# A change to a kernel

A Trainium2 kernel in raw Bass. Each change is traced through the code before it is run; then its result is given, and at the end why.

## The inputs

From the reference program:

~~~python
D_MODEL = 1024
BATCH = 1
SEQ = 1024
DEPTH = 1
MIX_WIDTH = D_MODEL
ATT_WIDTH = MIX_WIDTH // 2
RNN_WIDTH = MIX_WIDTH - ATT_WIDTH
N_ATT_HEADS = 4
ATT_HEAD_DIM = ATT_WIDTH // N_ATT_HEADS
QK_DIM = ATT_HEAD_DIM // 2
N_RNN_BLOCKS = 8
RNN_BLOCK = RNN_WIDTH // N_RNN_BLOCKS
CONV_WIDTH = 4
LRU_C = 8.0
N_GROUPS = 4
EXPERTS_PER_GROUP = 8
N_EXPERTS = N_GROUPS * EXPERTS_PER_GROUP
TOP_K = 2
EXPERT_FF = D_MODEL // 2
Q_BLOCK = 128
MOE_CHUNK = 128
NORM_EPS = 1e-6
HEAD_NORM_EPS = 1e-5
IN_COLS = 3 * ATT_WIDTH + 2 * RNN_WIDTH
kernel_name = 'hymba_diffattn_rglru_hiermoe'
_drawn_inputs = setup_inputs
def setup_inputs(seed: int = 0) -> dict:
    key = jax.random.key(seed)
    ks = jax.random.split(key, 24)
    f32 = jnp.float32
    nrm = lambda k, shape, scale: jax.random.normal(k, shape, f32) * scale
    u = jax.random.uniform(ks[12], (DEPTH, RNN_WIDTH), f32, 0.9, 0.999)
    sa = u ** (1.0 / LRU_C)
    return {
        'x': jax.random.normal(ks[0], (BATCH, SEQ, D_MODEL), f32),
        'mix_norm_w': 1.0 + nrm(ks[1], (DEPTH, D_MODEL), 0.02),
        'w_in': nrm(ks[2], (DEPTH, D_MODEL, IN_COLS), D_MODEL ** -0.5),
        'lambda_q1': nrm(ks[3], (DEPTH, QK_DIM), 0.1),
        'lambda_k1': nrm(ks[4], (DEPTH, QK_DIM), 0.1),
        'lambda_q2': nrm(ks[5], (DEPTH, QK_DIM), 0.1),
        'lambda_k2': nrm(ks[6], (DEPTH, QK_DIM), 0.1),
        'head_norm_w': 1.0 + nrm(ks[7], (DEPTH, ATT_HEAD_DIM), 0.02),
        'conv_w': nrm(ks[8], (DEPTH, CONV_WIDTH, RNN_WIDTH), CONV_WIDTH ** -0.5),
        'conv_b': nrm(ks[9], (DEPTH, RNN_WIDTH), 0.01),
        'w_rgate': nrm(ks[10], (DEPTH, N_RNN_BLOCKS, RNN_BLOCK, RNN_BLOCK), RNN_BLOCK ** -0.5),
        'b_rgate': nrm(ks[11], (DEPTH, RNN_WIDTH), 0.01),
        'w_igate': nrm(ks[13], (DEPTH, N_RNN_BLOCKS, RNN_BLOCK, RNN_BLOCK), RNN_BLOCK ** -0.5),
        'b_igate': nrm(ks[14], (DEPTH, RNN_WIDTH), 0.01),
        'lru_lambda': jnp.log(sa) - jnp.log1p(-sa),
        'w_out': nrm(ks[15], (DEPTH, MIX_WIDTH, D_MODEL), MIX_WIDTH ** -0.5),
        'ffn_norm_w': 1.0 + nrm(ks[16], (DEPTH, D_MODEL), 0.02),
        'w_router_group': nrm(ks[17], (DEPTH, D_MODEL, N_GROUPS), D_MODEL ** -0.5),
        'b_router_group': nrm(ks[18], (DEPTH, N_GROUPS), 0.01),
        'w_router_expert': nrm(ks[19], (DEPTH, D_MODEL, N_EXPERTS), D_MODEL ** -0.5),
        'b_router_expert': nrm(ks[20], (DEPTH, N_EXPERTS), 0.01),
        'w_exp_gate': nrm(ks[21], (DEPTH, N_EXPERTS, D_MODEL, EXPERT_FF), D_MODEL ** -0.5),
        'w_exp_up': nrm(ks[22], (DEPTH, N_EXPERTS, D_MODEL, EXPERT_FF), D_MODEL ** -0.5),
        'w_exp_down': nrm(ks[23], (DEPTH, N_EXPERTS, EXPERT_FF, D_MODEL), EXPERT_FF ** -0.5),
        'final_norm_w': 1.0 + nrm(jax.random.fold_in(key, 99), (D_MODEL,), 0.02),
    }
def setup_inputs(seed=0):
    import zlib
    import numpy as np
    out = dict(_drawn_inputs(seed))
    spreads = {}
    factors = {'lambda_q2': 35.024,
     'b_rgate': 35.199,
     'b_igate': 33.283,
     'b_router_group': 3.235,
     'b_router_expert': 4.45,
     'final_norm_w': 8.156}
    for name, (base, spread) in spreads.items():
        noise = np.random.default_rng([zlib.crc32(name.encode()), seed]).standard_normal(out[name].shape)
        drawn = base * np.exp(spread * noise) if base else spread * noise
        out[name] = __import__('jax').numpy.asarray(drawn.astype(out[name].dtype))
    for name, factor in factors.items():
        out[name] = (out[name] * factor).astype(out[name].dtype)
    return out
~~~

## The kernel

This version passes the check below. Parts that the changes do not touch are left out, as marked.

~~~python
from contextlib import ExitStack
import concourse.bass as bass
from concourse import mybir
P = 128
F32 = mybir.dt.float32
F32R = mybir.dt.float32r
I32 = mybir.dt.int32
U32 = mybir.dt.uint32
ALU = mybir.AluOpType
ACT = mybir.ActivationFunctionType
AX = mybir.AxisListType
SEQ = 1024
D = 1024
KT = D // P
TT = SEQ // P
HALF = 512
HEADS = 4
DH = 128
QK = 64
CT = 4
# ... lines 21 to 23 left out
NG = 4
EPG = 8
NE = NG * EPG
# ... lines 27 to 29 left out
CHUNKS = NE + NX
BIG = 1e30
class Link:
    def __init__(self, eng, sem):
        self.eng, self.sem, self.n, self.i, self.per, self.mark = eng, sem, 0, None, 0, 0
    def loop(self, i, per):
        self.i, self.per, self.mark = i, per, self.n
    def again(self, i):
        assert self.n - self.mark == self.per, (self.n - self.mark, self.per)
        self.n, self.i = self.mark, i
    def end(self, times):
        assert self.n - self.mark == self.per, (self.n - self.mark, self.per)
        self.n, self.i = self.mark + self.per * times, None
# ... lines 43 to 46 left out
def span(start, n):
    return slice(start, start + n) if isinstance(start, int) else bass.ds(start, n)
def split_products(pe, out, lh, ll, rh, rl, start, stop):
# ... lines 50 to 54 left out
    for o, h in zip(out, range(len(out))):
        last = nc_mm(o, ll, rh[h], start=False, stop=stop)
    return last
def project_and_recur(nc, io, persist):
    mixT, qkvT, ident = persist["mixT"], persist["qkvT"], persist["ident"]
    with ExitStack() as ctx:
        sb = lambda name, shape, dt=F32: ctx.enter_context(nc.sbuf_tensor(name, shape, dt))
# ... lines 62 to 75 left out
        ps = [ctx.enter_context(nc.psum_tensor(f"ps_proj{n}", [P, 2, HALF], F32)) for n in range(2)]
        ps_t = [ctx.enter_context(nc.psum_tensor(f"ps_turn{n}", [P, 2, HALF], F32)) for n in range(2)]
# ... lines 78 to 93 left out
        turned = sem("turned")
# ... lines 95 to 155 left out
        def _(act):
# ... lines 157 to 160 left out
            def square(i, c):
                act.wait_ge(x_in[c], i * 16 + 16)
                act.wait_ge(turned, i * 2 + (c + 1))
                link(act.activation(xn_sb[c][:, :], x_sb[c][:, :], ACT.Square,
                                    accum_out=stat[:, 0, bass.ds(i * 2 + c, 1)]))
                act.activation(stat[:, 1, bass.ds(i * 2 + c, 1)], stat[:, 0, bass.ds(i * 2 + c, 1)], ACT.Sqrt,
                               bias=eps[:, 0:1], scale=1.0 / D).then_inc(root_ready, 1)
# ... lines 168 to 187 left out
            def gates(i, c):
# ... lines 189 to 191 left out
                link(act.activation(r_sb[:, :], ps_t[0][:, :, :].rearrange("p a n -> p (a n)"), ACT.Sigmoid,
                                    bias=chan[:, bass.ds(t + 20, 1)]))
                act.activation(i_sb[:, :], ps_t[1][:, :, :].rearrange("p a n -> p (a n)"), ACT.Sigmoid,
                               bias=chan[:, bass.ds(t + 24, 1)]).then_inc(gates_read, 1)
                act.activation(t_sb[:, :], r_sb[:, :], ACT.Tanh, scale=soft[:, 6, bass.ds(t, 1)]).then_inc(tanh_ready, 1)
                act.activation(a_sb[:, :], r_sb[:, :], ACT.Exp, scale=soft[:, 7, bass.ds(t, 1)]).then_inc(tanh_ready, 1)
                act.wait_ge(ratio_ready, t + 1)
                act.activation(t_sb[:, :], t_sb[:, :], ACT.Sqrt).then_inc(sqrt_ready, 1)
                act.activation(mixT[:, bass.ds(t, 1)], mixT[:, bass.ds(t, 1)], ACT.Gelu_apprx_tanh).then_inc(gelu_ready, 1)
# ... lines 201 to 224 left out
        def _(dve):
            link = Link(dve, dve_own)
            dve.sem_inc(x_free, 2)
            dve.sem_inc(w_free, 2)
            dve.sem_inc(lru_done, 1)
# ... lines 230 to 232 left out
            lam = chan[:, 28:32]
# ... lines 234 to 245 left out
            link(dve.scalar_tensor_tensor(out=soft[:, 5, :], in0=soft[:, 5, :], scalar=1.0, in1=soft[:, 3, :],
                                          op0=ALU.add, op1=ALU.mult))
            link(dve.scalar_tensor_tensor(out=soft[:, 5, :], in0=soft[:, 5, :], scalar=2.0, in1=soft[:, 0, :],
                                          op0=ALU.mult, op1=ALU.add))
            link(dve.tensor_scalar(soft[:, 6, :], soft[:, 5, :], 8.0, None, ALU.mult))
            dve.tensor_scalar(soft[:, 7, :], soft[:, 5, :], -8.0, None, ALU.mult).then_inc(soft_ready, 1)
            def scale(i, c):
                dve.wait_ge(root_ready, i * 2 + (c + 1))
                link(dve.reciprocal(stat[:, 2, bass.ds(i * 2 + c, 1)], stat[:, 1, bass.ds(i * 2 + c, 1)]))
# ... lines 255 to 257 left out
                dve.sem_inc(x_free, 1)
                dve.sem_inc(xn_ready, 1)
            def low(i, c):
                dve.wait_ge(hi_out, i * 2 + (c + 1))
                at = bass.ds(i * 2 * P + c * P, P)
                dve.tensor_tensor(hT_lo[:, :, at], ps_t[c][:, :, :].rearrange("p a (k n) -> p (a k) n", n=P),
                                  hT_hi[:, :, at].bitcast(F32), ALU.subtract).then_inc(lo_out, 1)
            dve.wait_ge(norm_w_in, 16)
            with dve.Fori(0, TT // 2) as i:
                link.loop(i, 4)
                scale(i, 0)
                scale(i, 1)
                low(i, 0)
                low(i, 1)
            link.end(TT // 2)
            def split_low(n, c):
                dve.wait_ge(w_hi_ready, n)
                ins = dve.tensor_tensor(w_lo[:, c % 2], w_raw[:, c // 2, :, (c % 2) * P:(c % 2 + 1) * P],
                                        w_hi[:, c % 2].bitcast(F32), ALU.subtract)
                ins.then_inc(w_lo_ready, 1)
                if c % 2 == 1:
                    dve.wait_ge(w_lo_ready, n)
                    dve.sem_inc(w_free, 1)
            def convolve(t):
                x_t = mixT[:, bass.ds(t + 4, 1)].rearrange("p o n -> p (o n)")
                link(dve.tensor_scalar(conv_x[:, :], x_t, chan[:, bass.ds(t + 12, 1)], chan[:, bass.ds(t + 16, 1)],
                                       ALU.mult, ALU.add))
                for back in (1, 2, 3):
                    link(dve.scalar_tensor_tensor(
                        out=conv_x[:, back:], in0=mixT[:, bass.ds(t + 4, 1), 0:SEQ - back].rearrange("p o n -> p (o n)"),
                        scalar=chan[:, bass.ds(t + 4 * (3 - back), 1)],
                        in1=conv_x[:, back:], op0=ALU.mult, op1=ALU.add))
                dve.sem_inc(conv_ready, 1)
            def recur(t):
                dve.wait_ge(tanh_ready, t * 2 + 2)
                link(dve.tensor_tensor(r_sb[:, :], a_sb[:, :], a_sb[:, :], ALU.mult))
                dve.scalar_tensor_tensor(out=t_sb[:, :], in0=r_sb[:, :], scalar=1.0, in1=t_sb[:, :],
                                         op0=ALU.add, op1=ALU.mult).then_inc(ratio_ready, 1)
# ... lines 296 to 298 left out
                link(dve.tensor_tensor_scan(r_sb[:, :], a_sb[:, :], i_sb[:, :], 0.0, ALU.mult, ALU.add))
                dve.wait_ge(gelu_ready, t + 1)
                gate = mixT[:, bass.ds(t, 1)].rearrange("p o n -> p (o n)")
                dve.tensor_tensor(gate, gate, r_sb[:, :], ALU.mult).then_inc(lru_done, 1)
            split_low(1, 0)
            with dve.Fori(0, 2) as i:
                for c in range(4):
                    split_low(i * 4 + (c + 2), (c + 1) % 4)
            with dve.Fori(0, 2) as i:
                link.loop(i, 2 * 8)
# ... lines 309 to 316 left out
            link.end(2)
# ... lines 318 to 320 left out
        def _(pe):
            for free, n in ((turned, 2), (lo_out, 2), (proj_done, 2), (proj_out, 2), (gates_done, 1), (gates_read, 1)):
                pe.sem_inc(free, n)
            pe.wait_ge(rows_in, 80)
            pe.wait_ge(consts, 1)
            pe.transpose(ps[0][:, 0, 0:32], rows[:, :], ident[0:32, 0:32]).then_inc(chan_t, 1)
            def turn(i, c):
                pe.wait_ge(xn_ready, i * 2 + (c + 1))
                pe.wait_ge(lo_out, i * 2 + (c + 1))
                for k in range(KT):
                    last = pe.transpose(ps_t[c][:, k // 4, (k % 4) * P:(k % 4 + 1) * P],
                                        xn_sb[c][:, k * P:(k + 1) * P], ident[:, :])
                last.then_inc(turned, 1)
            with pe.Fori(0, TT // 2) as i:
# ... lines 335 to 337 left out
            def tile(n, c):
                pe.wait_ge(w_lo_ready, n)
                pe.wait_ge(proj_out, n)
                for k in range(KT):
                    last = split_products(pe, [ps[c % 2][:, h, :] for h in range(2)],
# ... lines 343 to 346 left out
                last.then_inc(proj_done, 1)
            def gates(t):
# ... lines 349 to 351 left out
                for g in range(2):
                    for h in range(2):
                        last = pe.matmul(ps_t[g][:, h, :], gate_cur[:, g, :], conv_x[:, h * HALF:(h + 1) * HALF],
                                         start=True, stop=True)
                last.then_inc(gates_done, 1)
            with pe.Fori(0, 2) as i:
                for c in range(4):
                    tile(i * 4 + (c + 1), c)
            with pe.Fori(0, 2) as i:
                for c in range(4):
                    tile(i * 4 + (c + 9), c)
                    if c % 2 == 0:
                        gates(i * 2 + c // 2)
            for c in range(4):
                tile(17 + c, c)
def attend(nc, io, persist):
    mixT, qkvT, ident, head_ss = (persist[n] for n in ("mixT", "qkvT", "ident", "head_ss"))
    with ExitStack() as ctx:
        sb = lambda name, shape, dt=F32: ctx.enter_context(nc.sbuf_tensor(name, shape, dt))
        sem = lambda name: ctx.enter_context(nc.semaphore(name))
        q_parts = sb("q_parts", [P, 2, SEQ], F32R)
        k_parts = sb("k_parts", [P, 2, SEQ], F32R)
# ... lines 374 to 382 stand in the diff
        lam = sb("lam", [P, 8])
        row_max = sb("row_max", [P, TT, 2])
        neg_max = sb("neg_max", [P, TT, 2])
        row_sum = sb("row_sum", [P, TT, 2])
        inv_sum = sb("inv_sum", [P, TT, 2])
        coef = sb("coef", [P, TT])
        ps_s = [ctx.enter_context(nc.psum_tensor(f"ps_s{c}", [P, SEQ], F32)) for c in range(2)]
        ps_t = ctx.enter_context(nc.psum_tensor("ps_t", [P, SEQ], F32))
        ps_o = [ctx.enter_context(nc.psum_tensor(f"ps_o{n}", [P, HALF], F32)) for n in range(2)]
        lam_loaded = sem("lam_loaded")
        lam_sums = sem("lam_sums")
        lam_exp = sem("lam_exp")
        pool_own = sem("pool_own")
        bias_ready = sem("bias_ready")
        v_ready = sem("v_ready")
        qk_high = sem("qk_high")
        qk_split = sem("qk_split")
        qk_in = [sem(f"qk_in{n}") for n in range(3)]
        scores_done = sem("scores_done")
        scores_read = sem("scores_read")
        max_ready = sem("max_ready")
        exp_done = sem("exp_done")
        att_ready = sem("att_ready")
        turned = sem("turned")
        turned_out = sem("turned_out")
        pv_done = sem("pv_done")
        out_scaled = sem("out_scaled")
        out_squared = sem("out_squared")
        dve_own = sem("dve_own2")
        dve_seen = sem("dve_seen")
        block = ctx.enter_context(nc.Block("attend"))
        loads = [(0, TT // 2, slice(HALF, SEQ), True, True), (1, TT - 1, slice(P, HALF), False, True),
                 (1, TT, slice(0, P), False, True), (2, TT, slice(0, HALF), True, False)]
# ... lines 416 to 425 stand in the diff
        def _(sp):
            for n, name in enumerate(("lambda_q1", "lambda_k1", "lambda_q2", "lambda_k2")):
                sp.dma_start(lam_in[:, n, :], io[name][0].partition_broadcast(P)).then_inc(lam_loaded, 16)
            def arrange(n, cols, want_q, want_k):
                for c in range(2):
                    src = slice(QK * c, QK * c + QK)
                    for row in range(2):
                        dst = slice(QK * row, QK * row + QK)
                        if want_k:
                            sp.dma_start(kk[dst, :, c, cols].bitcast(F32), k_parts[src, :, cols].bitcast(F32)
                                         ).then_inc(qk_in[n], 16)
                        if want_q:
                            sp.dma_start(qq[dst, c, cols].bitcast(F32), q_parts[src, row, cols].bitcast(F32)
                                         ).then_inc(qk_in[n], 16)
            sp.wait_ge(qk_split, 2)
            arrange(0, slice(0, SEQ), True, True)
            with sp.Fori(1, HEADS) as h:
                sp.wait_ge(qk_split, h * 2 + 2)
                for n, used, cols, want_q, want_k in loads:
                    sp.wait_ge(scores_done, h * TT + (used - TT))
                    arrange(n, cols, want_q, want_k)
        @block.gpsimd
        def _(pool):
            pool.iota(bias8[:, :], [[8, SEQ]], base=-8 * (SEQ - P), channel_multiplier=-8,
                      allow_small_or_imprecise_dtypes=True).then_inc(pool_own, 1)
            pool.wait_ge(pool_own, 1)
            pool.affine_select(out=bias8[:, :], in_=bias8[:, :], compare_op=ALU.is_ge, fill=-BIG,
                               base=SEQ - P, pattern=[[-1, SEQ]], channel_multiplier=1).then_inc(pool_own, 1)
            pool.wait_ge(pool_own, 2)
            with pool.Fori(0, HEADS) as h:
                pool.wait_ge(scores_read, h * TT + 1)
                pool.sem_inc(pool_own, 1)
                pool.tensor_scalar(bias8[:, :], bias8[:, :], 2.0 ** (-8.0 / HEADS), 1.0,
                                   ALU.mult, ALU.mult).then_inc(bias_ready, 1)
                pool.tensor_copy(vT[:, :], tile(qkvT, h + 8)).then_inc(v_ready, 1)
        @block.scalar
        def _(act):
            act.wait_ge(lam_sums, 2)
            act.activation(lam[:, 2:4], lam[:, 0:2], ACT.Exp).then_inc(lam_exp, 1)
# ... lines 465 to 499 stand in the diff
            dve.sem_inc(scores_read, 1)
            dve.wait_ge(lam_loaded, 64)
            for n in range(2):
                dve.tensor_tensor_reduce(lam_in[:, 2 * n, :], lam_in[:, 2 * n, :], lam_in[:, 2 * n + 1, :], 1.0, 0.0,
                                         ALU.mult, ALU.add, lam[:, n:n + 1]).then_inc(lam_sums, 1)
            dve.wait_ge(lam_exp, 1)
            link(dve.tensor_tensor(lam[:, 4:5], lam[:, 3:4], lam[:, 2:3], ALU.subtract))
            link(dve.tensor_scalar(lam[:, 5:6], lam[:, 4:5], -LAM_INIT, None, ALU.add))
            def split(h):
# ... lines 509 to 554 stand in the diff
                pe.sem_inc(free, n)
            for n in range(1, 3):
                pe.sem_inc(qk_in[n], 16 * dmas[n])
            def scores(h, s):
                if s == 0:
                    for n in range(2):
                        pe.wait_ge(qk_in[n], h * (16 * dmas[n]) + 16 * dmas[n])
                if s == TT // 2:
                    pe.wait_ge(qk_in[2], h * (16 * dmas[2]) + 16 * dmas[2])
                pe.wait_ge(scores_read, h * TT + (s + 1))
                qt = slice(tile_of[s] * P, tile_of[s] * P + P)
                for c in range(2):
                    for part in range(2):
                        for lo in range(0, width[s], HALF):
                            cols = slice(lo, min(lo + HALF, width[s]))
# ... lines 570 to 601 stand in the diff
def tile_steps(eng, emit, link=None, per=0):
    for b in (-1, 0, 1):
        emit(0, b)
    with eng.Fori(0, 2) as i:
        if link:
            link.loop(i, per)
        emit(i, 2)
        emit(i, 3)
    if link:
        link.end(2)
    for b in (6, 7, 8, 9):
        emit(0, b)
def need(eng, sem, value):
    if not isinstance(value, int) or value > 0:
        eng.wait_ge(sem, value)
def mix_out(nc, io, persist):
    mixT, ident, head_ss, logits = (persist[n] for n in ("mixT", "ident", "head_ss", "logits"))
    with ExitStack() as ctx:
        sb = lambda name, shape, dt=F32: ctx.enter_context(nc.sbuf_tensor(name, shape, dt))
# ... lines 621 to 626 left out
        heads_n = sb("heads_n", [P, 2, HEADS * DH])
# ... lines 628 to 632 left out
        head_w = sb("head_w", [P, DH])
        head_r = sb("head_r", [P, HEADS * TT])
# ... lines 635 to 638 left out
        ps_c = [ctx.enter_context(nc.psum_tensor(f"ps_c{n}", [P, HALF], F32)) for n in range(2)]
        ps_y = [ctx.enter_context(nc.psum_tensor(f"ps_y{n}", [P, D], F32)) for n in range(2)]
        ps_h = ctx.enter_context(nc.psum_tensor("ps_h", [P, D], F32))
# ... lines 642 to 668 left out
        def _(sp):
# ... lines 670 to 678 left out
            def emit(a, b):
                if at := stage(a, b, -1):
                    n, half, par = at
                    need(sp, x2_ready, n - 1)
                    sp.dma_start(x_sb[:, par], io["x"][0][span(n * P, P), :]).then_inc(x_in[par], 16)
                if at := stage(a, b, 1):
                    n, half, par = at
                    sp.wait_ge(x2_ready, n + 1)
                    sp.dma_start(persist["x2_d"][span(n * P, P), :], x2_sb[:, par]).then_inc(x2_out[par], 16)
                    sp.wait_ge(hn_ready, n + 1)
                    for copy in range(2):
                        sp.dma_start(persist["hn_d"][copy][span(n * P, P), :], hn_sb[:, par]).then_inc(hn_out[par], 16)
            tile_steps(sp, emit)
# ... lines 692 to 699 left out
        def _(act):
            link = Link(act, act_own)
            act.wait_ge(eps_set, 2)
            act.activation(head_r[:, :], head_ss[:, :], ACT.Sqrt, bias=eps[:, 0:1], scale=1.0 / DH).then_inc(head_root, 1)
            def emit(a, b):
                if at := stage(a, b, -1):
                    n, half, par = at
                    need(act, y_done, n - 1)
                    act.wait_ge(c_turned, n + 1)
                    act.activation(c_hi[:, par, 0:4], ps_c[par][:, :].rearrange("p (k n) -> p k n", n=P),
                                   ACT.Copy).then_inc(c_high, 1)
                    act.activation(c_hi[:, par, 4:8], mixT[:, 0:4, span(n * P, P)], ACT.Copy).then_inc(c_high, 1)
                if isinstance(a, int) and b == -1:
                    for k in k_order:
                        for n, (lo, hi) in enumerate(wout_loads):
                            if k == lo:
                                act.wait_ge(wout_in[n], 16)
                        act.activation(wout_hi[:, k], wout_raw[:, k], ACT.Copy).then_inc(wout_high, 1)
                if at := stage(a, b, 0):
                    n, half, par = at
                    act.wait_ge(x2_ready, n + 1)
                    need(act, hn_out[par], half * 32)
                    need(act, hn_turned, n - 1)
                    link(act.activation(hn_sb[:, par], x2_sb[:, par], ACT.Square, accum_out=stat[:, 0, span(n, 1)]))
                    act.activation(stat[:, 1, span(n, 1)], stat[:, 0, span(n, 1)], ACT.Sqrt, bias=eps[:, 1:2],
                                   scale=1.0 / D).then_inc(root_ready, 1)
                if at := stage(a, b, 1):
                    n, half, par = at
                    act.wait_ge(hn_turned, n + 1)
                    act.wait_ge(routed, n)
                    act.activation(hnT[:, par], ps_h[:, :].rearrange("p (k n) -> p k n", n=P), ACT.Copy).then_inc(hnT_ready, 1)
            tile_steps(act, emit, link, 2)
        @block.vector
        def _(dve):
            link = Link(dve, dve_own)
            dve.sem_inc(logits_ready, 1)
            dve.sem_inc(routed, 1)
# ... lines 737 to 740 left out
            def emit(a, b):
                if at := stage(a, b, -1):
                    n, half, par = at
                    need(dve, c_turned, n - 1)
                    for h in range(HEADS):
                        ins = dve.scalar_tensor_tensor(out=heads_n[:, par, h * DH:(h + 1) * DH],
# ... lines 747 to 749 left out
                    ins.then_inc(heads_ready, 1)
# ... lines 751 to 760 left out
                if at := stage(a, b, 0):
# ... lines 762 to 765 left out
                    dve.tensor_tensor(x2_sb[:, par], ps_y[par][:, :], x_sb[:, par], ALU.add).then_inc(x2_ready, 1)
# ... lines 767 to 770 left out
                if at := stage(a, b, 2):
                    n, half, par = at
                    dve.wait_ge(routed, n + 2)
                    dve.tensor_tensor(logits[:, span(n, 1)].rearrange("p o n -> p (o n)"), ps_c[par][:, 0:NG + NE],
                                      b_rt[:, :], ALU.add).then_inc(logits_ready, 1)
            tile_steps(dve, emit, link, 2)
        @block.tensor
        def _(pe):
            def mix(n, par, js):
                for j in js:
# ... lines 781 to 783 left out
                    mm = split_products(pe, [ps_y[par][:, h * HALF:(h + 1) * HALF] for h in range(2)],
# ... lines 785 to 789 left out
            def emit(a, b):
                own = stage(a, b, 0)
                if own:
                    pe.wait_ge(c_split, own[0] + 1)
                    need(pe, x2_ready, own[0] - 1)
                    mix(own[0], own[2], range(KT // 2))
                if at := stage(a, b, -1):
                    n, half, par = at
                    pe.wait_ge(heads_ready, n + 1)
                    need(pe, c_split, n - 1)
                    need(pe, logits_ready, n - 2)
                    for h in range(HEADS):
                        mm = pe.transpose(ps_c[par][:, h * DH:(h + 1) * DH], heads_n[:, par, h * DH:(h + 1) * DH], ident[:, :])
                    mm.then_inc(c_turned, 1)
                if at := stage(a, b, 2):
                    n, half, par = at
                    pe.wait_ge(hnT_ready, n + 1)
                    if isinstance(n, int):
                        need(pe, logits_ready, n)
                    for k in range(KT):
                        mm = pe.matmul(ps_c[par][:, 0:NG + NE], hnT[:, par, k], w_rt[:, k], start=k == 0, stop=k == KT - 1)
                    mm.then_inc(routed, 1)
                if own:
                    mix(own[0], own[2], range(KT // 2, KT)).then_inc(y_done, 1)
                if at := stage(a, b, 1):
                    n, half, par = at
                    pe.wait_ge(hn_ready, n + 1)
                    need(pe, hnT_ready, n)
                    for k in range(KT):
                        mm = pe.transpose(ps_h[:, k * P:(k + 1) * P], hn_sb[:, par, k * P:(k + 1) * P], ident[:, :])
                    mm.then_inc(hn_turned, 1)
# ... lines 821 to 824 left out
    if isinstance(s, int) and s in (0, NE):
# ... lines 826 to 855 left out
def route(nc, io, persist):
    logits, gates, extra = (persist[n] for n in ("logits", "gates", "extra"))
    with ExitStack() as ctx:
        sb = lambda name, shape, dt=F32: ctx.enter_context(nc.sbuf_tensor(name, shape, dt))
# ... lines 860 to 879 left out
        before = sb("before", [P, NX, NE])
# ... lines 881 to 895 left out
        ps = ctx.enter_context(nc.psum_tensor("ps_pos", [P, HALF], F32))
        ps_e = ctx.enter_context(nc.psum_tensor("ps_entry", [P, HALF], F32))
# ... lines 898 to 1012 left out
        def _(pe):
# ... lines 1014 to 1019 left out
            for n in range(2 * TT):
                mm = pe.matmul(ps_e[:, 0:CHUNKS], at_place[:, n, :], in_chunk[:, n, :], start=n == 0, stop=n == 2 * TT - 1)
# ... lines 1022 to 1024 left out
def experts(nc, io, persist):
    ident, extra = persist["ident"], persist["extra"]
# ... lines 1027 to 1029 left out
    with ExitStack() as ctx:
        sb = lambda name, shape, dt=F32: ctx.enter_context(nc.sbuf_tensor(name, shape, dt))
# ... lines 1032 to 1045 left out
        ps_y = ctx.enter_context(nc.psum_tensor("ps_y5", [P, 2, HALF], F32))
        ps_t = ctx.enter_context(nc.psum_tensor("ps_t5", [P, 2, HALF], F32))
# ... lines 1048 to 1085 left out
        def turn_x(pe, q, par):
            for k in range(KT):
                mm = pe.transpose(ps_t[:, k // 4, (k % 4) * P:(k % 4 + 1) * P], x_sb[:, par, k * P:(k + 1) * P], ident[:, :])
# ... lines 1089 to 1101 left out
        def turn_h(pe, q, n):
            pe.wait_ge(q.h_ready, n + 1)
            for f in range(FT):
                mm = pe.transpose(ps_t[:, 0, f * P:(f + 1) * P], h_sb[:, f * P:(f + 1) * P], ident[:, :])
# ... lines 1106 to 1137 left out
        def _(sp):
            def emit(s, half, par):
                if has(s, -2):
                    sp.wait_ge(m.split_low, unit_number(s, KT))
                    load_gate_up(sp, io, persist, m, s + 2, par)
                if has(s, 2):
                    await_y(sp, m, half - 1, par)
                if has(s, -1) and not (isinstance(s, int) and s == 0):
                    sp.wait_ge(m.split_low, unit_number(s, UNITS))
                    load_down(sp, io, persist, m, s + 1, 1 - par)
                if isinstance(s, int) and s == NE - 1:
                    sp.wait_ge(m.split_low, unit_number(s, KT))
                    sp.dma_start(x2_all(persist), persist["x2_d"].rearrange("(t p) n -> p t n", p=P)
                                 ).then_inc(persist["x2_in"], 16)
# ... lines 1152 to 1180 left out
        def _(act):
            def emit(s, half, par):
                for u in range(UNITS):
                    if u == 1 and has(s):
                        x_high(act, m, s, par)
                    if u == 1 and has(s, 1):
                        act.wait_ge(m.units_done, unit_number(s - 1, KT))
                        need(act, m.h_ready, s - 1)
                        silu(act, m, 1 - par)
                    if u == KT + 1 and has(s, 1):
                        h_high(act, m, s - 1)
                    if u < KT and has(s):
                        if u == 0:
                            act.wait_ge(m.gu_in[par], half * 32 + 32)
                        high(act, m, unit_number(s, u), slot(s, u), u, par)
                    if u >= KT and has(s, 1):
                        if u == KT:
                            act.wait_ge(m.d_in[1 - par], (half + par) * 16)
                        high(act, m, unit_number(s, u), slot(s, u), u, 1 - par)
# ... lines 1200 to 1214 left out
        def _(dve):
# ... lines 1216 to 1220 left out
            def emit(s, half, par):
                for u in range(UNITS):
                    if u == 1 and has(s):
                        x_low(dve, m, s, par)
                    if u == 1 and has(s, 1):
                        hidden(dve, m, s - 1, 1 - par)
                    if u == 5 and has(s, 2):
                        take(s - 2, par)
                    if u == KT + 1 and has(s, 1):
                        h_low(dve, m, s - 1)
                    if (u < KT and has(s)) or (u >= KT and has(s, 1)):
                        low(dve, m, unit_number(s, u), slot(s, u), u, par if u < KT else 1 - par)
# ... lines 1233 to 1247 left out
        def _(pe):
# ... lines 1249 to 1253 left out
            def emit(s, half, par):
                if isinstance(s, int) and s == 0:
                    turn_next(0, 0, 0)
                for u in range(KT):
                    if u == KT // 2 and has(s, 1):
                        turn_h(pe, m, s - 1)
                    if has(s):
                        if u == 0:
                            pe.wait_ge(m.x_ready, s + 1)
                            need(pe, m.h_ready, s - 1)
                        products(pe, m, unit_number(s, u), slot(s, u), gate_up[par], x_hi[:, par, u], x_lo[:, par, u],
                                 u == 0, u == KT - 1)
                if has(s, -1):
                    turn_next(s + 1, half + par, 1 - par)
                if has(s, 1):
                    pe.wait_ge(m.h_split, s)
                    need(pe, m.y_ready, s - 1)
                    for f in range(FT):
                        products(pe, m, unit_number(s, KT + f), slot(s, KT + f), rows_y, h_hi[:, f], h_lo[:, f],
                                 f == 0, f == FT - 1)
# ... lines 1274 to 1287 left out
def combine(nc, io, persist, out):
    gates, x2_in, x2_sb = persist["gates"], persist["x2_in"], x2_all(persist)
    with ExitStack() as ctx:
        sb = lambda name, shape, dt=F32: ctx.enter_context(nc.sbuf_tensor(name, shape, dt))
# ... lines 1292 to 1324 left out
        def _(dve):
            link = Link(dve, dve_own)
            def add(t):
# ... lines 1328 to 1346 left out
        def _(act):
            link = Link(act, act_own)
            act.wait_ge(eps_set, 1)
            for t in range(TT):
                act.wait_ge(sum_ready, t + 1)
                link(act.activation(y_sb[:, 0, t], x2_sb[:, t], ACT.Square, accum_out=stat[:, 0, t:t + 1]))
                act.activation(stat[:, 1, t:t + 1], stat[:, 0, t:t + 1], ACT.Sqrt, bias=eps[:, 0:1],
                               scale=1.0 / D).then_inc(root_ready, 1)
def build(nc, io, out):
    with ExitStack() as ctx:
        persist = {
            "ident": ctx.enter_context(nc.sbuf_tensor("ident", [P, P], F32)),
        }
        persist["head_ss"] = ctx.enter_context(nc.sbuf_tensor("head_ss", [P, HEADS * TT], F32))
        persist["logits"] = ctx.enter_context(nc.sbuf_tensor("logits", [P, TT, NG + NE], F32))
        persist["gates"] = ctx.enter_context(nc.sbuf_tensor("gates", [P, 2, TT], F32))
        persist["extra"] = ctx.enter_context(nc.sbuf_tensor("extra", [P, NX + 1], I32))
        persist["x2_d"] = nc.dram_tensor("x2_d", (SEQ, D), F32).ap()
        persist["hn_d"] = nc.dram_tensor("hn_d", (2, SEQ, D), F32).ap()
        persist["y_d"] = nc.dram_tensor("y_d", (2 * SEQ, D), F32).ap()
        persist["entries"] = ctx.enter_context(nc.sbuf_tensor("entries", [P, CHUNKS], I32))
        with nc.sbuf_tensor("mixT", [P, 2 * CT, SEQ], F32) as mixT:
            persist["mixT"] = mixT
            with nc.sbuf_tensor("qkvT", [P, 12, SEQ], F32) as qkvT:
# ... lines 1371 to 1374 left out
        persist["x2_in"] = ctx.enter_context(nc.semaphore("x2_in"))
        with ExitStack() as moe:
            persist["gu_raw"] = moe.enter_context(nc.sbuf_tensor("gu_raw", [P, 2, 2, KT, FF], F32))
            persist["d_raw"] = moe.enter_context(nc.sbuf_tensor("d_raw", [P, 2, FT, D], F32))
            persist["main_sems"] = StepSems(lambda name: moe.enter_context(nc.semaphore(name)), "main", 2)
# ... lines 1380 to 1400 left out
~~~

## The check

Each version is built for the chip and then run in the instruction-level simulator with its race detector on. The run must end, and the outputs must be finite and agree with the reference within bounds. A version can fail by a data race, a semaphore race, a deadlock, NaN or inf, wrong values, a read of memory that it has not written, or a refusal by the build. The simulator fills memory that was never written with NaN and refuses most reads of bytes that still belong to an earlier tile.

## Change 1, to the kernel above

~~~diff
--- before.py
+++ after.py
@@ -374,9 +374,9 @@
         qq = sb("qq", [P, 2, SEQ], F32R)
         kk = sb("kk", [P, 2, 2, SEQ], F32R)
         vT = sb("vT", [P, SEQ])
-        v_nat = sb("v_nat", [P, TT, DH])
+        v_nat = sb("v_nat", [P, HEADS, TT, DH])
         bias8 = sb("bias8", [P, SEQ])
-        prob = sb("prob", [P, 3, 2, SEQ])
+        prob = sb("prob", [P, 4, 2, SEQ])
         attT = sb("attT", [P, 2, SEQ])
         junk = sb("junk", [P, 2, DH])
         lam_in = sb("lam_in", [P, 4, QK])
@@ -416,10 +416,29 @@
         dmas = [8, 8, 4]
         width = [(TT - s) * P for s in range(TT)]
         tile_of = [TT - 1 - s for s in range(TT)]
-        def heads(eng, body):
-            with eng.Fori(0, HEADS - 1) as h:
-                body(h, False)
-            body(HEADS - 1, True)
+        def pipeline(eng, emit, link=None, per=0):
+            for s in range(TT):
+                emit(0, s)
+            with eng.Fori(1, HEADS - 1) as h:
+                if link:
+                    link.loop(h - 1, per)
+                for s in range(TT):
+                    emit(h, s)
+            if link:
+                link.end(HEADS - 2)
+            for s in range(TT):
+                emit(HEADS - 1, s)
+            for s in range(4):
+                emit(HEADS, s)
+        def behind(h, s, k):
+            head, e = (h, s - k) if s >= k else (h - 1, s - k + TT)
+            return None if isinstance(h, int) and not 0 <= head < HEADS else (h * TT + (s - k), head, e)
+        def last(h):
+            return isinstance(h, int) and h >= HEADS - 1
+        def turn_number(h, s):
+            return h * (TT + 1) + (s - 1 if s == 0 or isinstance(h, int) and h == HEADS else s)
+        def v_number(h):
+            return 1 if isinstance(h, int) and h == 0 else h * (TT + 1)
         def tile(tensor, n):
             return tensor[:, span(n, 1)].rearrange("p o n -> p (o n)")
         @block.sync
@@ -465,35 +484,33 @@
             def split(h):
                 act.activation(q_parts[:, 0], tile(qkvT, h), ACT.Copy).then_inc(qk_high, 1)
                 act.activation(k_parts[:, 0], tile(qkvT, h + 4), ACT.Copy).then_inc(qk_high, 1)
-            def body(h, last):
-                for s in range(TT + 4):
-                    if s == 0:
-                        act.wait_ge(turned, h * (TT + 1) + 1)
-                        act.wait_ge(pv_done, h * TT + 2)
-                        act.activation(v_nat[:, :, :], ps_t[:, :].rearrange("p (k n) -> p k n", n=P),
-                                       ACT.Copy).then_inc(turned_out, 1)
-                    if 2 <= s < TT + 2:
-                        e = s - 2
-                        act.wait_ge(turned, h * (TT + 1) + (e + 2))
-                        act.wait_ge(pv_done, h * TT + (e + 1))
-                        act.activation(attT[:, e % 2, 0:width[e]], ps_t[:, 0:width[e]], ACT.Copy).then_inc(turned_out, 1)
-                    if s < TT:
-                        act.wait_ge(max_ready, h * TT + (s + 1))
-                        for c in range(2):
-                            ins = act.activation(prob[:, s % 3, c, 0:width[s]], prob[:, s % 3, c, 0:width[s]], ACT.Exp,
-                                                 bias=neg_max[:, s, c:c + 1], scale=QK ** -0.5,
-                                                 accum_out=row_sum[:, s, c:c + 1])
-                        ins.then_inc(exp_done, 1)
-                    if s == TT - 3 and not last:
-                        split(h + 1)
-                    if s >= 4:
-                        e = s - 4
-                        act.wait_ge(out_scaled, h * TT + (e + 1))
-                        act.activation(junk[:, e % 2], ps_o[e % 2][:, 0:DH], ACT.Square, scale=inv_sum[:, e, 0:1],
-                                       accum_out=head_ss[:, span(h * TT + tile_of[e], 1)]
-                                       ).then_inc(out_squared, 1)
+            def emit(h, s):
+                if s == 1 and not (isinstance(h, int) and h == HEADS):
+                    act.wait_ge(turned, v_number(h))
+                    act.activation(v_nat[:, span(h, 1)].rearrange("p o k n -> p (o k) n"),
+                                   ps_t[:, :].rearrange("p (k n) -> p k n", n=P), ACT.Copy).then_inc(turned_out, 1)
+                if at := behind(h, s, 2):
+                    n, head, e = at
+                    act.wait_ge(turned, turn_number(h, s))
+                    act.wait_ge(pv_done, n + 1)
+                    act.activation(attT[:, e % 2, 0:width[e]], ps_t[:, 0:width[e]], ACT.Copy).then_inc(turned_out, 1)
+                if at := behind(h, s, 0):
+                    n, head, e = at
+                    act.wait_ge(max_ready, n + 1)
+                    for c in range(2):
+                        ins = act.activation(prob[:, e % 4, c, 0:width[e]], prob[:, e % 4, c, 0:width[e]], ACT.Exp,
+                                             bias=neg_max[:, e, c:c + 1], scale=QK ** -0.5,
+                                             accum_out=row_sum[:, e, c:c + 1])
+                    ins.then_inc(exp_done, 1)
+                if s == TT - 3 and not last(h):
+                    split(h + 1)
+                if at := behind(h, s, 4):
+                    n, head, e = at
+                    act.wait_ge(out_scaled, n + 1)
+                    act.activation(junk[:, e % 2], ps_o[e % 2][:, 0:DH], ACT.Square, scale=inv_sum[:, e, 0:1],
+                                   accum_out=head_ss[:, span(head * TT + tile_of[e], 1)]).then_inc(out_squared, 1)
             split(0)
-            heads(act, body)
+            pipeline(act, emit)
         @block.vector
         def _(dve):
             link = Link(dve, dve_own)
@@ -509,46 +526,40 @@
                 dve.wait_ge(qk_high, h * 2 + 2)
                 dve.tensor_tensor(q_parts[:, 1], tile(qkvT, h), q_parts[:, 0].bitcast(F32), ALU.subtract).then_inc(qk_split, 1)
                 dve.tensor_tensor(k_parts[:, 1], tile(qkvT, h + 4), k_parts[:, 0].bitcast(F32), ALU.subtract).then_inc(qk_split, 1)
-            def body(h, last):
-                for s in range(TT + 4):
-                    if s < TT:
-                        if s == 0:
-                            dve.wait_ge(bias_ready, h + 1)
-                        dve.wait_ge(scores_done, h * TT + (s + 1))
-                        dve.sem_inc(dve_seen, 1)
-                        b = bias8[:, SEQ - width[s]:SEQ]
-                        dve.tensor_tensor_reduce(prob[:, s % 3, 0, 0:width[s]], ps_s[0][:, 0:width[s]], b, 1.0, -3e38,
-                                                 ALU.add, ALU.max, row_max[:, s, 0:1])
-                        link(dve.tensor_tensor_reduce(prob[:, s % 3, 1, 0:width[s]], ps_s[1][:, 0:width[s]], b, 1.0,
-                                                      -3e38, ALU.add, ALU.max, row_max[:, s, 1:2]))
-                        dve.sem_inc(scores_read, 1)
-                        dve.tensor_scalar(neg_max[:, s, :], row_max[:, s, :], -(QK ** -0.5), None,
-                                          ALU.mult).then_inc(max_ready, 1)
-                    if 1 <= s < TT + 1:
-                        e = s - 1
-                        dve.wait_ge(exp_done, h * TT + (e + 1))
-                        link(dve.reciprocal(inv_sum[:, e, :], row_sum[:, e, :]))
-                        link(dve.scalar_tensor_tensor(out=coef[:, e:e + 1], in0=row_sum[:, e, 0:1], scalar=lam[:, 5:6],
-                                                      in1=inv_sum[:, e, 1:2], op0=ALU.mult, op1=ALU.mult))
-                        dve.scalar_tensor_tensor(out=prob[:, e % 3, 0, 0:width[e]], in0=prob[:, e % 3, 1, 0:width[e]],
-                                                 scalar=coef[:, e:e + 1], in1=prob[:, e % 3, 0, 0:width[e]],
-                                                 op0=ALU.mult, op1=ALU.add).then_inc(att_ready, 1)
-                    if s == TT - 3 and not last:
-                        split(h + 1)
-                    if s >= 4:
-                        e = s - 4
-                        dve.wait_ge(pv_done, h * TT + (e + 3))
-                        qt = slice(tile_of[e] * P, tile_of[e] * P + P)
-                        o = mixT[:, span(h + 4, 1), qt]
-                        dve.tensor_scalar(o.rearrange("p o n -> p (o n)"), ps_o[e % 2][:, 0:DH], inv_sum[:, e, 0:1], None,
-                                          ALU.mult).then_inc(out_scaled, 1)
+            def emit(h, s):
+                if at := behind(h, s, 0):
+                    n, head, e = at
+                    if s == 0:
+                        dve.wait_ge(bias_ready, h + 1)
+                    dve.wait_ge(scores_done, n + 1)
+                    dve.sem_inc(dve_seen, 1)
+                    b = bias8[:, SEQ - width[e]:SEQ]
+                    dve.tensor_tensor_reduce(prob[:, e % 4, 0, 0:width[e]], ps_s[0][:, 0:width[e]], b, 1.0, -3e38,
+                                             ALU.add, ALU.max, row_max[:, e, 0:1])
+                    link(dve.tensor_tensor_reduce(prob[:, e % 4, 1, 0:width[e]], ps_s[1][:, 0:width[e]], b, 1.0,
+                                                  -3e38, ALU.add, ALU.max, row_max[:, e, 1:2]))
+                    dve.sem_inc(scores_read, 1)
+                    dve.tensor_scalar(neg_max[:, e, :], row_max[:, e, :], -(QK ** -0.5), None,
+                                      ALU.mult).then_inc(max_ready, 1)
+                if at := behind(h, s, 1):
+                    n, head, e = at
+                    dve.wait_ge(exp_done, n + 1)
+                    link(dve.reciprocal(inv_sum[:, e, :], row_sum[:, e, :]))
+                    link(dve.scalar_tensor_tensor(out=coef[:, e:e + 1], in0=row_sum[:, e, 0:1], scalar=lam[:, 5:6],
+                                                  in1=inv_sum[:, e, 1:2], op0=ALU.mult, op1=ALU.mult))
+                    dve.scalar_tensor_tensor(out=prob[:, e % 4, 0, 0:width[e]], in0=prob[:, e % 4, 1, 0:width[e]],
+                                             scalar=coef[:, e:e + 1], in1=prob[:, e % 4, 0, 0:width[e]],
+                                             op0=ALU.mult, op1=ALU.add).then_inc(att_ready, 1)
+                if s == TT - 3 and not last(h):
+                    split(h + 1)
+                if at := behind(h, s, 4):
+                    n, head, e = at
+                    dve.wait_ge(pv_done, n + 3)
+                    o = mixT[:, span(head + 4, 1), tile_of[e] * P:tile_of[e] * P + P]
+                    dve.tensor_scalar(o.rearrange("p o n -> p (o n)"), ps_o[e % 2][:, 0:DH], inv_sum[:, e, 0:1], None,
+                                      ALU.mult).then_inc(out_scaled, 1)
             split(0)
-            with dve.Fori(0, HEADS - 1) as h:
-                link.loop(h, 3 * TT)
-                body(h, False)
-            link.again(HEADS - 1)
-            body(HEADS - 1, True)
-            link.end(HEADS)
+            pipeline(dve, emit, link, per=3 * TT)
         @block.tensor
         def _(pe):
             for free, n in ((turned_out, 1), (pv_done, 2), (out_squared, 2)):
@@ -570,32 +581,32 @@
                             mm = pe.matmul(ps_s[c][:, cols], qq[:, c, qt], kk[:, part, c, cols], start=part == 0,
                                            stop=part == 1)
                 mm.then_inc(scores_done, 1)
-            def body(h, last):
-                for s in range(TT + 3):
-                    if s < TT:
-                        scores(h, s)
-                    if s == 0:
-                        pe.wait_ge(turned_out, h * (TT + 1) + 1)
-                        pe.wait_ge(v_ready, h + 1)
-                        for k in range(TT):
-                            mm = pe.transpose(ps_t[:, k * P:(k + 1) * P], vT[:, k * P:(k + 1) * P], ident[:, :])
-                        mm.then_inc(turned, 1)
-                    if 2 <= s < TT + 2:
-                        e = s - 2
-                        pe.wait_ge(att_ready, h * TT + (e + 1))
-                        pe.wait_ge(turned_out, h * (TT + 1) + (e + 2))
-                        for k in range(TT - e):
-                            mm = pe.transpose(ps_t[:, k * P:(k + 1) * P], prob[:, e % 3, 0, k * P:(k + 1) * P], ident[:, :])
-                        mm.then_inc(turned, 1)
-                    if s >= 3:
-                        e = s - 3
-                        pe.wait_ge(turned_out, h * (TT + 1) + (e + 3))
-                        pe.wait_ge(out_squared, h * TT + (e + 1))
-                        for k in range(TT - e):
-                            mm = pe.matmul(ps_o[e % 2][:, 0:DH], attT[:, e % 2, k * P:(k + 1) * P], v_nat[:, k, :],
-                                           start=k == 0, stop=k == TT - e - 1)
-                        mm.then_inc(pv_done, 1)
-            heads(pe, body)
+            def emit(h, s):
+                if behind(h, s, 0):
+                    scores(h, s)
+                if s == 1 and not (isinstance(h, int) and h == HEADS):
+                    pe.wait_ge(turned_out, v_number(h))
+                    pe.wait_ge(v_ready, h + 1)
+                    for k in range(TT):
+                        mm = pe.transpose(ps_t[:, k * P:(k + 1) * P], vT[:, k * P:(k + 1) * P], ident[:, :])
+                    mm.then_inc(turned, 1)
+                if at := behind(h, s, 2):
+                    n, head, e = at
+                    pe.wait_ge(att_ready, n + 1)
+                    pe.wait_ge(turned_out, turn_number(h, s))
+                    for k in range(TT - e):
+                        mm = pe.transpose(ps_t[:, k * P:(k + 1) * P], prob[:, e % 4, 0, k * P:(k + 1) * P], ident[:, :])
+                    mm.then_inc(turned, 1)
+                if at := behind(h, s, 3):
+                    n, head, e = at
+                    pe.wait_ge(turned_out, (turn_number(h, s - 1) if s else turn_number(h - 1, TT - 1)) + 1)
+                    pe.wait_ge(out_squared, n + 1)
+                    for k in range(TT - e):
+                        mm = pe.matmul(ps_o[e % 2][:, 0:DH], attT[:, e % 2, k * P:(k + 1) * P],
+                                       v_nat[:, span(head, 1), k, :].rearrange("p o n -> p (o n)"),
+                                       start=k == 0, stop=k == TT - e - 1)
+                    mm.then_inc(pv_done, 1)
+            pipeline(pe, emit)
 def stage(a, b, k):
     n, half, par = a * 2 + (b - k), a + (b - k) // 2, (b - k) % 2
     return None if isinstance(a, int) and not 0 <= n < TT else (n, half, par)
~~~

### Trace

1. Hunks in order.
 - Buffers: `v_nat` gains a HEADS dimension (4 to 16 KiB per partition); `prob` goes from 3 to 4 slots (24 to 32 KiB).
 - Helpers: `heads` becomes `pipeline`, `behind`, `last`, `turn_number`, `v_number`.
 - ACT: the V copy moves from s=0 to s=1 and loses its `pv_done` wait. The attT copy, exp and square now run across heads. Touches `ps_t`, `attT`, `prob`, `junk`, `head_ss`, `turned`, `turned_out`.
 - DVE: max, combine and scale run across heads, and the link accounting changes.
 - PE: V turn at s=1, attention turn 2 steps behind, PV 3 steps behind, reading `v_nat` at `span(head, 1)`.

2. Space. Large tensors live in attend: mixT 32, qkvT 48, q_parts 8, k_parts 8, qq 8, kk 16, vT 4, v_nat 16, bias8 4, prob 32, attT 8, junk 1, lam_in 1: 186 KiB. ident, logits and the small ones add about 3 KiB. The Trainium skill's SBUF page gives about 208 KiB usable, so there is room. PSUM is unchanged: 4+2+2 = 8 banks.

3. `behind`. At h=0, s=1, k=2 the head is -1, so None. At h=1, s=0, k=2: n=6, head 0, e=6. At h=4: k=0 gives None for all s; k=1 gives e=7 at s=0 and None after; k=2 gives e=6,7; k=3 gives 5,6,7; k=4 gives 4..7. Every tile 0..31 is emitted once per stage. For a register h (1, 2), head is h or h-1, never negative.

4. Does `turn_number` match the order of `ps_t` uses? PE: V(0) is #1, att e=0..5 of head 0 are #2..#7. At (1,0) att e=6 is #8; at (1,1) V(1) is #9 and then att e=7 is #10; (1,2) is #11, (1,7) is #16. Formula: (0,2)=2, (0,7)=7, (1,0)=8, `v_number(1)`=9, (1,1)=10, (1,2)=11. Tail: (3,7)=34, (4,0)=35, (4,1)=36, with no V turn. All agree. PE presets `turned_out` to 1, so turn #k waiting for k means copy #k-1 is done. ACT waits for `turned` at k, in the same order. `ps_t` is thus handed back and forth; no bank conflict there.

5. PV waits. PV of tile n waits for its attT copy: `turn_number(h, s - 1) + 1`, or at s=0 `turn_number(h - 1, TT - 1) + 1`. (1,0): 8, and copy #7 brings 1+7=8. (1,1): 9, copy #8. (2,2): 20, where att e=7 of head 1 is #19, bringing 20. (4,2): 37, the final total. Each names the intended copy. At (h,3), the first PV of a head, the wait is beyond the V copy, so `v_nat[head]` is written by then.

6. With `pv_done` gone from the V copy, can ACT overwrite V still in use? At (1,1) ACT writes `v_nat[:, 1]` while PV 6 and 7 of head 0 have still to read `v_nat[:, 0]`. Separate regions for all four heads, each written once; the removed wait guards nothing now.

7. attT and ps_o. The attT copy n waits for `pv_done >= n + 1`; preset 2 plus PV n-2 gives n+1, which frees slot n%2. TT is even, so parity runs on over heads. PV n waits for `out_squared >= n + 1`: square n-2, which itself followed scale n-2. DVE waits for `pv_done >= n + 3` = 2+(n+1). At n=31: 34, the total. ACT square n waits for scale n, so two readers do not meet in one bank.

8. prob slots. Max n+4 overwrites slot n%4. DVE waits there for `scores_done >= n + 5`; on PE scores n+4 come after the turn of n at step n+2, and the Trainium skill's TensorE page says MATMULs complete in program order. ACT's exp n was seen by combine n, whose `att_ready` the turn waited for. 8 is a multiple of 4, so no slot jumps at a head boundary.

9. Statistics indexed by e are reused 8 tiles later, now without a drain between heads. `inv_sum[e]`: square n reads it at ACT step n+4; reciprocal n+8 waits for exp n+8, which ACT emits at step n+8 behind the square, on a queue the skill calls strict FIFO. Is FIFO alone completion? Another chain closes it: PV n+2 waits for square n's `out_squared`, and its `pv_done` is waited for by scale n+2 on DVE at step n+6, before step n+9. `row_sum[e]`: combine n finishes before its `att_ready`; the PE turn of n precedes scores n+8, hence max n+8 and exp n+8. `neg_max[e]`: max n+8 follows combine n's wait for exp n.

10. vT and bias8. Pool copies vT for head h after `scores_read >= h * TT + 1`, that is after tile 8h-1 was read. V(h-1)'s turn at (h-1,1) precedes scores at (h-1,2) on PE, so its read is over. V(h) waits for `v_ready >= h + 1`. bias8 is rescaled after the last read of the previous head and awaited at s=0.

11. q_parts and k_parts. `split(h + 1)` at s=5 follows exp/max of tile (h,5), whose scores came after the `qk_in[2]` wait at s=4, so the load DMAs are complete. Splits run at h=0,1,2 and `last(3)` stops it; `qk_split` reaches h*2+2 as SP expects.

12. Link. In the loop DVE has one link per max and two per combine, 8 each: 24 = `3 * TT`. The prologue has 8+14=22; with the two `lam` links before it, 24 is put into `mark` by `loop`. The loop variable starts at 1 and `h - 1` is passed, so the iteration index starts at 0; `end(HEADS - 2)` adds 48. The call method's lines are left out; its printed bookkeeping is consistent. ACT and PE pass no link.

13. Deadlock? At step n, PE scores need max n-1; turn n-2 needs combine n-2 from DVE step n-1, which needs exp n-2 from ACT step n-2. PV n-3 needs the copy and square n-5 from ACT step n-1, which need PE steps n-1 and n-2 and DVE step n-1. ACT's exp n sits behind the copy of PE's turn at step n, which needs nothing later than step n-1, except that at (h,1) the turn also needs ACT's V copy of the same step, which stands ahead of that copy on ACT. At (h,1) ACT's V copy needs PE's V turn, which needs Pool, which needs DVE step (h-1,7). At (h,0) PE's scores wait for SP, which needs the earlier head's scores and the split from (h-1,5). Every edge goes backward.

14. Operands. `v_nat[:, span(h, 1)]` flattens to [P, 8, 128], matching `ps_t`. The moving operand `v_nat[:, span(head, 1), k, :]` becomes [P, 128], fp32 SBUF, at partition 0. A register offset on a TensorE operand is new among the printed lines; the Trainium skill does not forbid it, and whether the builder has an obstacle cannot be read here.

15. Weighing. The counts, slots and links close. The riskiest new access is PE's read of `v_nat` at a register-held head beside the V copy of the next head; separate head regions and the `turned_out` wait of step 5 close it. The forecast is a pass, with the register-addressed moving operand as the remaining doubt.

Verdict before the run: it passes the check (chance of passing: 87 in 100).

### Result

The version passed the check.

## Why change 1 passed

A near version deadlocked:

~~~text
DeadlockException: Deadlock detected!
simulate(): machine quiescent with 9 timeline(s) still parked — deadlock:
  Core 0: PE waits for ACT, ACT waits for PE.
  The program has branches, so an instruction said to be still to come may never run.
  Core 0: PE is stuck at I-3168 (Matmult, kernel.py:598): turned_out (Sem152) is 36 and must be >= 37. ACT I-1978 (Activation, kernel.py:496) would add 1, but comes 1 instruction after I-1977, where ACT is stuck.
  Core 0: ACT is stuck at I-1977 (EventSemaphore, just before kernel.py:496): turned (Sem151) is 35 and must be >= 37. PE I-3168 (Matmult, kernel.py:598) would add 1, but PE is stuck at it.
[cut]
~~~

From that version to this one:

~~~diff
--- before.py
+++ after.py
@@ -437,5 +437,5 @@
             return isinstance(h, int) and h >= HEADS - 1
         def turn_number(h, s):
-            return h * (TT + 1) + (s if s else -1)
+            return h * (TT + 1) + (s - 1 if s == 0 or isinstance(h, int) and h == HEADS else s)
         def v_number(h):
             return 1 if isinstance(h, int) and h == 0 else h * (TT + 1)
~~~

The weakest place is the count on `ps_t`, because one number stream serves V turns and attention turns and the V turn now falls at `s == 1`. Each real head makes nine turns, so four heads make 36. The drain at `h == HEADS` has attention turns but no V turn, since both engines test `s == 1 and not (isinstance(h, int) and h == HEADS)`. Its last turn, at (4,1), is therefore number 36. The line `s - 1 if s == 0 or isinstance(h, int) and h == HEADS else s` gives 35 at (4,0) and 36 at (4,1).

The near version returned `s` there, so 36 + 1 = 37. PE at I-3168 wanted `turned_out` at 37, but it held 36: the preset 1 plus 35 copies. ACT at I-1977 wanted `turned` at 37, but it held 35. The 36th copy stood behind ACT's wait and the 36th turn behind PE's, so neither could move. With 36, both waits are met and the last PV waits for 36 + 1 = 37, the final total.

The rule comes from the code: a wait on a running count must name the increments that can precede it. The message confirms it.

The trace in hindsight. The forecast was right. Step 4 decided it: it numbered the turns through the tail, "(4,0)=35, (4,1)=36, with no V turn", exactly where the near version failed; step 5 carried this to the last PV's wait of 37. Step 12 leaned on the left-out call method of `Link`, and step 14 left open whether the builder takes a register-held head in PE's `v_nat` operand; the pass settles both for this build and simulator. A run on a chip is not run.

To carry over. When a per-head loop becomes a pipeline with a drain iteration, recount every shared semaphore number in the drain, where a stage that each full iteration contributes (here the V turn) is absent.
